# A change to a kernel

A Trainium2 kernel in Tile. Each change is traced through the code before it is run; then its result is given, and at the end why.

## The inputs

From the reference program:

~~~python
D_MODEL = 1024
BATCH = 1
SEQ = 256
DEPTH = 2
HEAD_DIM = 64
HEADS_A = 8
HEADS_B = 8
HEADS_C = 8
WIDTH = HEADS_A * HEAD_DIM
N_BRANCH = 3
ROPE_DIM = HEAD_DIM // 4
ROPE_THETA = 500000.0
MOBA_BLOCK = 256
MOBA_TOPK = 3
MOBA_Q_CHUNK = 32
IDX_HEADS = 8
IDX_DIM = 64
DSA_TOPK_MAX = 256
Q_BLOCK = 128
RMS_EPS = 1e-6
SECTION_SIZES = (
    WIDTH, WIDTH, WIDTH, WIDTH,
    WIDTH, WIDTH, WIDTH, WIDTH,
    WIDTH, WIDTH, WIDTH, WIDTH,
    IDX_HEADS * IDX_DIM, IDX_DIM, IDX_HEADS,
    HEADS_C,
    N_BRANCH * D_MODEL,
)
D_IN = sum(SECTION_SIZES)
SPLIT_POINTS = tuple(int(v) for v in np.cumsum(SECTION_SIZES)[:-1])
kernel_name = "hybrid_moba_dsa_fox_gated_trunk"
_drawn_inputs = setup_inputs
def setup_inputs(seed: int = 0) -> dict:
    key = jax.random.key(seed)
    ks = jax.random.split(key, 8)
    x = jax.random.normal(ks[0], (BATCH, SEQ, D_MODEL), jnp.float32)
    norm_gain = 1.0 + 0.05 * jax.random.normal(ks[1], (DEPTH, D_MODEL), jnp.float32)
    w_in = jax.random.normal(ks[2], (DEPTH, D_MODEL, D_IN), jnp.float32) * D_MODEL ** -0.5
    forget_bias = 3.0 + 0.5 * jax.random.normal(ks[3], (DEPTH, HEADS_C), jnp.float32)
    w_branch = jax.random.normal(ks[4], (DEPTH, N_BRANCH, WIDTH, D_MODEL), jnp.float32) * WIDTH ** -0.5
    w_out = jax.random.normal(ks[5], (DEPTH, D_MODEL, D_MODEL), jnp.float32) * (0.5 * D_MODEL ** -0.5)
    final_gain = 1.0 + 0.05 * jax.random.normal(ks[6], (D_MODEL,), jnp.float32)
    return {"x": x, "norm_gain": norm_gain, "w_in": w_in, "forget_bias": forget_bias,
            "w_branch": w_branch, "w_out": w_out, "final_gain": final_gain}
def setup_inputs(seed=0):
    import zlib
    import numpy as np
    out = dict(_drawn_inputs(seed))
    spreads = {}
    factors = {'norm_gain': 4.025}
    for name, (base, spread) in spreads.items():
        noise = np.random.default_rng([zlib.crc32(name.encode()), seed]).standard_normal(out[name].shape)
        drawn = base * np.exp(spread * noise) if base else spread * noise
        out[name] = __import__('jax').numpy.asarray(drawn.astype(out[name].dtype))
    for name, factor in factors.items():
        out[name] = (out[name] * factor).astype(out[name].dtype)
    return out
~~~

## The kernel

This version passes the check below. Parts that the changes do not touch are left out, as marked.

~~~python
from contextlib import ExitStack
import numpy as np
import concourse.bass as bass
import concourse.tile as tile
from concourse import mybir
from concourse._compat import with_exitstack
F32 = mybir.dt.float32
F32R = mybir.dt.float32r
AF = mybir.ActivationFunctionType
ALU = mybir.AluOpType
L = 2
S = 256
D = 1024
DIN = 9808
W = 512
KC = D // 128
EPS = 1e-6
MASKED = 1e30
FLOOR = -3.0e38
TAKEN = -3.3e38
COL = dict(qa=0, ka=512, va=1024, ga=1536, qb=2048, kb=2560, vb=3072, gb=3584,
           qc=4096, kc=4608, vc=5120, gc=5632, qi=6144, ki=6656, mg=6736)
NR = {"a": 0, "b": 1, "c": 2}
C_ID, C_UT, C_MASK, C_ROPE, C_TOK, C_FB, C_END = 0, 128, 256, 512, 1024, 1088, 1152
ATANH = (2.0, 0.666663146821, 0.400249102795, 0.279606027472, 0.281783350867)
SWAP = list(range(8, 16)) + list(range(0, 8)) + list(range(16, 32))
R_RING = 6
R_RAW = 4
MOVING = {("V", 0): 192, ("V", 1): 256, ("C", 0): 192, ("C", 1): 320, ("O", 0): 192, ("O", 1): 320}
TAIL = {"ACT": 95.0, "DVE": 85.0, "POOL": 0.0, "PE": 0.0, "SP": 0.0}
STEP = 24.0
SPLIT_LEAD = 2.0
MARGIN = 200.0
QK_MARGIN = 1000.0
WARM = 12
MTH = 8
NC1 = 4
LAND = 1200.0
X1_KEY = -94.7
NORM_KEY = (-50, -46)
W_KEY = (-50, 0.5)
PARTS = ((0, 1), (1, 2), (2, 4), (4, 8))
NB1 = 2
UNIT_ORDER = ((6, 1), (3, 1), (3, 2), (2, 1), (1, 2), (1, 1))
EARLY = 1.5
HT_KEY = (-50, 0.5)
BANKS = ("proj", "s", "t", "o")
def constants(forget_bias):
    c = np.zeros((128, C_END), np.float32)
    i = np.arange(128)
    c[:, C_ID:C_ID + 128] = np.eye(128)
    c[:, C_UT:C_UT + 128] = i[:, None] <= i[None, :]
    diag = np.where(i[None, :] <= i[:, None], 0.0, MASKED)
    c[:, C_MASK + 128:C_MASK + 256] = diag
    inv = np.power(np.float32(500000.0), -np.arange(0, 16, 2, dtype=np.float32) / np.float32(16))
    ang = np.arange(S, dtype=np.float32)[None, :] * inv.astype(np.float32)[:, None]
    cos, sin = np.cos(ang).astype(np.float32), np.sin(ang).astype(np.float32)
    ct = np.ones((128, S), np.float32)
    st = np.zeros((128, S), np.float32)
    for b in (0, 64):
        ct[b:b + 8] = cos
        ct[b + 8:b + 16] = cos
        st[b:b + 8] = -sin
        st[b + 8:b + 16] = sin
    c[:, C_ROPE:C_ROPE + 256] = ct
    c[:, C_ROPE + 256:C_ROPE + 512] = st
    for t in range(2):
        cs, sn = cos[:, t * 128:(t + 1) * 128].T, sin[:, t * 128:(t + 1) * 128].T
        c[:, C_TOK + 16 * t:C_TOK + 16 * t + 16] = np.concatenate([cs, cs], 1)
        c[:, C_TOK + 32 + 16 * t:C_TOK + 48 + 16 * t] = np.concatenate([-sn, sn], 1)
    c[:, C_FB:C_FB + 8 * L] = forget_bias.reshape(1, 8 * L)
    return c
SHIFT = {
    22: -4, 23: -6, 25: -1.5, 28: -2, 29: -4, 32: -1, 34: -1, 35: -4.5, 47: -0.5, 71: -4, 72: -4.5, 82: -4, 90: -4,
    91: -4, 100: -8, 224: -4, 226: -6, 231: -6, 274: -2.5, 315: -6, 321: 1, 330: -1, 338: -1, 339: -4, 340: -1,
    341: -3, 342: 0.5, 343: -2.5, 345: -1, 348: -2, 351: 1, 375: -2, 377: -3, 382: -1, 396: 1, 399: -2, 436: 1,
    448: -2, 455: -4, 476: -4, 478: -4, 479: -4, 482: -7.5, 484: -7.5, 487: -4, 490: -1, 492: -2, 499: -3, 520: -1,
    524: -0.5, 525: -1, 528: -6, 533: -3, 536: -2, 541: -4.5, 545: -0.5, 576: -11.5, 578: -1, 581: -0.5, 618: -1,
    632: -2, 641: -1, 652: -2, 653: 2, 654: -4, 661: -2, 681: -0.5, 688: -5, 767: -1, 797: -1, 842: 2, 873: 2,
    883: -1, 885: -1, 887: -1, 888: -1, 898: -2, 961: -1, 964: -1, 967: -2, 974: -2, 1081: -2, 1087: 1, 1142: -2,
    1151: 1, 1175: -1, 1191: -1, 1215: 1, 1224: -2, 1229: -0.5, 1235: -4.5, 1241: -4, 1244: -2, 1290: -5,
    1292: -0.5, 1323: -6, 1327: -6.5, 1342: -2, 1356: 2, 1364: 1, 1368: -2, 1372: -1.5, 1374: -1, 1375: -2,
    1376: -2, 1379: 2, 1380: -2, 1402: -2, 1436: -1, 1451: -0.5, 1466: -1, 1715: 1, 1722: -1, 1726: 2, 1737: -1,
    1738: -7, 1749: 2, 1755: 1, 1763: 1, 1767: -2, 1768: 2, 1781: 2, 1787: -2, 1811: -1, 1816: -2, 1822: 1,
    1830: -1, 1832: 2, 1833: -2, 1835: -1, 1852: -1, 1856: -1, 1881: -0.5, 1953: 1, 1992: -5, 1998: -2, 2000: -2,
    2001: -0.5, 2004: -4, 2006: -4, 2007: -1, 2009: -2, 2013: -1, 2018: -1, 2038: -1, 2039: -8.5, 2040: -6,
    2043: -5, 2044: -8, 2046: -4, 2048: -2, 2049: -0.5, 2050: -1, 2051: -0.5, 2052: 1.5, 2056: -4, 2059: -3.5,
    2082: -4, 2106: -4, 2121: -1.5, 2131: -4, 2140: -2, 2145: -2, 2160: -0.5, 2166: -4, 2210: -2, 2279: 1, 2336: -2,
    2350: 2, 2413: 2, 2475: 2, 2488: -1, 2495: -1, 2594: -2, 2739: -2, 2743: -1, 2744: -2, 2748: 2, 2749: -2,
    2751: -1, 2768: 2, 2789: -2, 2791: 1, 2794: -2.5, 2795: 1, 2804: -5, 2811: 2, 2833: -2, 2837: -1, 2839: -3,
    2842: -2, 2851: -4, 2862: -5, 2876: -4, 2881: -2, 2889: -5, 2890: 2, 2950: -5, 2951: -1, 2954: -3, 2955: -3,
}
CUR = [""]
PLAN_T = [0]
PREV = {}
class Tok:
    def __init__(self):
        self.w, self.r = [], []
class Buf(Tok):
    def __init__(self, tag):
        super().__init__()
        self.tag, self.left, self.slot, self.end = tag, 0, None, 0.0
        self.no, self.last = None, None
# ... lines 104 to 106 left out
class Plan:
    def __init__(self):
        self.ops, self.tags, self.made, self.taken = [], {}, {}, {}
    def tag(self, name, tiles):
        self.tags[name] = [[0.0, t] for t in tiles]
# ... lines 112 to 141 left out
    def seen(d, e):
        if d.eng == e == "PE":
            return d.end
        if d.eng == "SP":
            return d.done + d.lag
        return d.done + (1500.0 if e == "SP" else 200.0 if d.eng == "PE" else 79.0 if e == "POOL" else 33.0)
    def run(self, slack):
        free, last = {"SP": 1700.0}, {}
# ... lines 150 to 225 left out
def t_act(n, ps):
    return (51.0 if ps else 94.0) + n / 1.2
def t_dve(n):
    return 68.0 + n / 0.96
def t_dve2(n):
    return 68.0 + n / 1.92
def t_pool(n):
    return 735.0
def t_mm(n):
    return (0.4414 if n < 512 else 0.4506) * n + 0.35
@with_exitstack
def hybrid_trunk(ctx, tc, x, w_in, w_branch, w_out, final_gain, consts, out):
    nc = tc.nc
    PE, ACT, DVE, POOL = nc.tensor, nc.scalar, nc.vector, nc.gpsimd
    pool = ctx.enter_context(tc.tile_pool(name="sb", bufs=1))
    psum = ctx.enter_context(tc.tile_pool(name="ps", bufs=1, space=bass.MemoryType.PSUM))
    ctx.enter_context(tc.manual_schedule())
    plan = Plan()
    def tag(name, n, shape, dt=F32):
        plan.tag(name, [pool.tile(shape, dt, name=f"{name}{i}") for i in range(n)])
    def ptag(name, n):
        plan.tag(name, [psum.tile([128, 512], F32, name=f"{name}{i}") for i in range(n)])
    def T(b):
        return b.slot[1]
    def pe(fn, cost, reads, writes, key, name="", margin=0.0, touch=()):
        o = plan.op([("PE", cost, fn)], reads, writes, key, 0.0, name, touch)
        o.margin = margin
        return o
    def act(fn, n, ps, reads, writes, key, name="", extra=0.0, touch=(), half=False):
        o = plan.op([("ACT", t_act(n, ps) + extra, fn)], reads, writes, key, 0.0, name, touch)
        o.half = half
    def dve(fn, n, reads, writes, key, name="", cost=None, touch=(), port=False, half=False):
        o = plan.op([("DVE", cost or t_dve(n), fn)], reads, writes, key, 0.0, name, touch)
        o.port, o.half = port, half
    def gps(fn, n, reads, writes, key, name="", cost=None):
        return plan.op([("POOL", cost or t_pool(n), fn)], reads, writes, key, 0.0, name)
    def dma(fn, nbytes, reads, writes, key, name="", lag=1900.0):
        return plan.op([("SP", nbytes / 330.0, fn)], reads, writes, key, lag, name)
    wh = [pool.tile([128, 1152], F32R, name=f"wh{i}") for i in range(R_RING)]
    fz = pool.tile([128, 6, 16], F32, name="fz")
    wl = [pool.tile([128, 1152], F32R, name=f"wl{i}") for i in range(R_RING)]
    ncs = pool.tile([128, 2, 8], F32, name="ncs")
    csum = pool.tile([128, 2, 8], F32, name="csum")
    V = [pool.tile([128, 2, 8, 128], F32R, name=f"v{i}") for i in range(2)]
    qs = [[pool.tile([128, S], F32R, name=f"q{p}{i}") for i in range(3)] for p in "hxy"]
    widx = pool.tile([128, 2, 8], F32, name="widx")
    hTh = pool.tile([128, KC, S], F32R, name="hTh")
    hTl = pool.tile([128, KC, S], F32R, name="hTl")
    og = [[pool.tile([128, 4, S], F32R, name=f"og{i}{p}") for p in "hl"] for i in range(2)]
    NBD = 3
    bd = [[pool.tile([128, 2, S], F32R, name=f"bd{i}{p}") for p in "hl"] for i in range(NBD)]
    pts = [pool.tile([128, 2, 384], F32R, name=f"pt{p}") for p in "hl"]
    cst = pool.tile([128, C_END], F32, name="cst")
    ident = cst[:, C_ID:C_ID + 128]
    ut = cst[:, C_UT:C_UT + 128]
    def causal(n):
        return cst[:, C_ROPE - n:C_ROPE]
    tok_t = [cst[:, C_TOK + 32 * i:C_TOK + 32 * i + 32].rearrange("p (t c) -> p t c", t=2) for i in range(2)]
    rope_t = (cst[:, C_ROPE:C_ROPE + 256], cst[:, C_ROPE + 256:C_ROPE + 512])
    ones = pool.tile([128, 128], F32, name="ones")
    xg = pool.tile([128, D + 128], F32, name="xg")
    gT = xg[:, D:D + L * KC].rearrange("p (l k) -> p l k", l=L)
    xs = [xg, pool.tile([128, D], F32, name="x1")]
    tmp6 = pool.tile([128, 1536], F32, name="tmp6")
    acc = pool.tile([128, KC, S], F32, name="acc")
    isc = pool.tile([128, 384], F32, name="isc")
    selb = pool.tile([128, 384], F32, name="selb")
    wf = pool.tile([128, S], F32, name="wf")
    cT = wf[:, :]
    half = pool.tile([128, 1], F32, name="half")
    small = pool.tile([128, 2, 4], F32, name="small")
    fsum = pool.tile([128, 2, 5], F32, name="fsum")
    kt = pool.tile([128, 2, 80], F32, name="kt")
    k_id, k_rope, k_gT, k_bdz, k_cst, k_wf, k_widx, k_lf, k_cs = (Tok() for _ in range(9))
    k_kt, k_kr = [Tok() for _ in range(2)], Tok()
    k_cT, k_row = Tok(), [Tok() for _ in range(6)]
    k_isc = [Tok() for _ in range(2)]
    k_selb = [Tok() for _ in range(2)]
    k_tmp = [Tok() for _ in range(2)]
    k_sq = [[Tok() for _ in range(5)] for _ in range(2)]
    k_x = [[Tok() for _ in range(2)] for _ in range(2)]
    k_ss = [[Tok() for _ in range(3)] for _ in range(2)]
    k_hT = [[[Tok() for _ in range(KC)] for _ in range(2)] for _ in range(2)]
    k_V = [[[Tok() for _ in range(2)] for _ in range(4)] for _ in range(2)]
    k_og = [[[Tok() for _ in range(4)] for _ in range(2)] for _ in range(2)]
    k_acc = [Tok() for _ in range(KC)]
    tag("raw", R_RAW, [128, 2048])
    plan.tag("wh", wh)
    plan.tag("wl", wl)
    plan.tag("qx", qs[1])
    plan.tag("qy", qs[2])
    plan.tag("qh", qs[0])
    plan.tag("pth", pts[:1])
    plan.tag("ptl", pts[1:])
    plan.tag("bd", bd)
    for nm, n, cols, dt in (("rsh", 2, S, F32), ("rr", 3, S, F32),
                            ("th", 1, S, F32), ("g", 2, S, F32), ("e", 4, 384, F32), ("st", 8, 8, F32),
                            ("fb", 2, 384, F32), ("ot", 2, S, F32), ("t8", 4, 8, F32), ("mth", MTH, S, F32)):
        tag(nm, n, [128, cols], dt)
    kr = pool.tile([128, 2, 2, 16], F32, name="kr")
    ptag("proj", 3)
    ptag("s", 2)
    ptag("t", 2)
    ptag("o", 1)
    chunks, pieces = {}, {}
    def shifted(kind, l):
        at = MOVING[kind, l]
        return [slice((at - base) % 512 // 4, (at - base) % 512 // 4 + 1024) for base in (128, 0)]
    def piece(key, ckey, ap, cshape, sel, shape, k, at=(slice(0, 1024), slice(0, 1024))):
        if key in pieces:
            return pieces[key]
        if ckey not in chunks:
            c = chunks[ckey] = Buf("raw")
            ca, cb = cshape
            def load():
                c.v = T(c)[:, :ca * cb].rearrange("p (a b) -> p a b", a=ca)
                nc.sync.dma_start(c.v, ap)
            dma(load, 512 * ca * cb * (1 if cb >= 128 else 2), [], [c], k - 12, f"dma {ckey}")
        c = chunks[ckey]
        a, b = shape
        p = pieces[key] = (Buf("wh"), Buf("wl"))
        def hi():
            p[0].v = T(p[0])[:, at[0]][:, :a * b].rearrange("p (a b) -> p a b", a=a)
            ACT.activation(p[0].v, sel(c.v), AF.Copy)
        def lo():
            p[1].v = T(p[1])[:, at[1]][:, :a * b].rearrange("p (a b) -> p a b", a=a)
            DVE.tensor_tensor(p[1].v, sel(c.v), p[0].v.bitcast(F32), op=ALU.subtract)
        act(hi, a * b, False, [c], [p[0]], k - SPLIT_LEAD, f"hi {key}")
        dve(lo, a * b, [c, p[0]], [p[1]], k - SPLIT_LEAD, f"lo {key}", port=True)
        return p
    def win_b(l, c0, i, k):
        src = w_in[l][:, c0:c0 + 256].rearrange("(k p) c -> p k c", p=128)
        return piece(("B", l, c0, i), ("B", l, c0), src, [8, 256],
                     lambda r: r[:, :, i * 128:(i + 1) * 128], [8, 128], k)
    def rows_a(kind, w, l, c0, i, k):
        src = w[l][(i // 2) * 512:(i // 2 + 1) * 512, c0:c0 + 512].rearrange("(k p) c -> p k c", p=128)
        a = (i % 2) * 2
        return piece((kind, l, c0, i), (kind, l, c0, i // 2), src, [4, 512], lambda r: r[:, a:a + 2, :], [2, 512], k,
                     shifted("O" if kind == "O" else "V", l))
    def wbr(l, n, j, k):
        src = w_branch[l][n][:, (j // 2) * 256:(j // 2 + 1) * 256].rearrange("(k p) c -> p k c", p=128)
        return piece(("Y", l, n, j // 2), ("Y", l, n, j // 2), src, [4, 256], lambda r: r, [4, 256], k)
    def split_to(hi, lo, src, n, ps, reads, wh, wl, key, scale=None, name=""):
        if scale is None:
            act(lambda: ACT.activation(hi(), src(), AF.Copy), n, ps, reads, [wh], key, name)
            dve(lambda: DVE.tensor_tensor(lo(), src(), hi().bitcast(F32), op=ALU.subtract), n,
                reads + [wh], [wl], key, name, port=not ps)
        else:
            act(lambda: ACT.activation(hi(), src(), AF.Copy, scale=scale), n, ps, reads, [wh], key, name)
            dve(lambda: DVE.scalar_tensor_tensor(lo(), src(), scale, hi().bitcast(F32), op0=ALU.mult,
                                                 op1=ALU.subtract), n, reads + [wh], [wl], key, name, port=not ps)
    def mm_ops(o, terms, cost, writes, key, name, first, last):
        n = len(terms)
        def emit():
            for i, (a, b, _) in enumerate(terms):
                PE.matmul(o(), a(), b(), start=first and i == 0, stop=last and i == n - 1)
        reads = list({id(r): r for t in terms for r in t[2]}.values())
        pe(emit, cost * n, reads, writes, key, name)
    units = [0]
    def unit(name):
        units[0] += 1
        return units[0] - 1
    hT_all = [[t for tl in k_hT[p] for t in tl] for p in range(2)]
    def unit_b(name, get, npart=128):
        u = unit(name)
        p = get(u)
        ps = Buf("proj")
        o = lambda: T(ps)[:npart, :S]
        his = [(lambda k=k: p[0].v[:, k], lambda k=k, h=h: h[:, k], [p[0]] + hT_all[i])
               for k in range(KC) for i, h in enumerate((hTh, hTl))]
        los = [(lambda k=k: p[1].v[:, k], lambda k=k: hTh[:, k], [p[1]] + hT_all[0]) for k in range(KC)]
        g, i, j = [], 0, 0
        for nh, nl in UNIT_ORDER:
            g += his[i:i + nh] + los[j:j + nl]
            i, j = i + nh, j + nl
        n = UNIT_ORDER[0][0]
        for a, b in ((0, n), (n, 12), (12, 18), (18, 24)):
            mm_ops(o, g[a:b], t_mm(256), [ps], u, name, a == 0, b == 24)
        return u, ps
    def unit_a(name, gets, t, ah, al, ra, c=0, n=512):
        u = unit(name)
        ps = Buf("proj")
        o = lambda: T(ps)[:, :n]
        for i in range(4):
            p = gets[i](u)
            g = []
            for k in (2 * i, 2 * i + 1):
                wh = lambda p=p, k=k: p[0].v[:, k % 2, c:c + n]
                g += [(lambda k=k: ah(k, t), wh, [p[0]] + ra[0](k)), (lambda k=k: al(k, t), wh, [p[0]] + ra[1](k))]
            for k in (2 * i, 2 * i + 1):
                wl = lambda p=p, k=k: p[1].v[:, k % 2, c:c + n]
                g += [(lambda k=k: ah(k, t), wl, [p[1]] + ra[0](k))]
            mm_ops(o, g, t_mm(n), [ps], u, name, i == 0, i == 3)
        return u, ps
    def rope(ps, key, np_=128):
        c, s = rope_t
        sh, r = Buf("rsh"), Buf("rr")
        a = lambda: T(ps)[:np_, :S]
        dve(lambda: DVE.stream_shuffle(T(sh)[:np_], a(), SWAP), S, [ps], [sh], key, "rope")
        gps(lambda: POOL.tensor_tensor(T(sh)[:np_], T(sh)[:np_], s[:np_], op=ALU.mult), S, [k_rope], [sh], key, "rope")
        dve(lambda: DVE.tensor_tensor(T(r)[:np_], a(), c[:np_], op=ALU.mult), S, [ps, k_rope], [r], key, "rope")
        gps(lambda: POOL.tensor_tensor(T(r)[:np_], T(r)[:np_], T(sh)[:np_], op=ALU.add), S, [sh], [r], key, "rope")
        return r
    def new_bd():
        b = Buf("bd")
        return b, [[Tok(), Tok(), Tok()] for _ in range(2)]
    HD = D // 2
# ... lines 433 to 447 left out
    def rstd(t, key, early):
        if not early:
            dve(lambda: DVE.scalar_tensor_tensor(small[:, t, 2:3], small[:, t, 0:1], EPS, small[:, t, 1:2], op0=ALU.add,
                                                 op1=ALU.add), 1, [k_ss[t][0], k_ss[t][1]], [k_ss[t][2]], key, "mean", 90.0)
        gps(lambda: POOL.tensor_tensor(small[:, t, 3:4], small[:, t, 2:3], half, op=ALU.pow), 0, [], [k_ss[t][2]],
            key, "rstd", 560.0)
    def scaled(i, src, t, reads, key):
        r = small[:, t, 3:4]
        o = tmp6[:, i * HD:(i + 1) * HD]
        if i == 0:
            act(lambda: ACT.activation(o, src, AF.Copy, scale=r), HD, False, reads + [k_ss[t][2]], [k_tmp[i]], key,
                "norm", 93.0)
        else:
            dve(lambda: DVE.tensor_scalar(o, src, r, None, op0=ALU.mult), HD, reads + [k_ss[t][2]], [k_tmp[i]], key,
                "norm", t_dve2(HD) + 61.0)
        return o
    def norm_to_hT(l, t, key, keys=None):
# ... lines 465 to 481 left out
        for b in range(KC // step):
# ... lines 483 to 485 left out
            def tr(b=b, ps=ps):
                for k in range(step):
                    c = b * step + k
                    PE.transpose(T(ps)[:, k * 128:(k + 1) * 128], tmp6[:, c * 128:(c + 1) * 128], ident)
            pe(tr, 110.0 * step, [k_tmp[b * step // 4], k_id] + parts[b:b + 1], [ps], key, "hT")
            for k in range(step):
                c = b * step + k
                sl = (slice(None), c, slice(t * 128, (t + 1) * 128))
                src = lambda ps=ps, k=k: T(ps)[:, k * 128:(k + 1) * 128]
                g = gT[:, l, c:c + 1]
                act(lambda sl=sl, src=src, g=g: ACT.activation(hTh[sl], src(), AF.Copy, scale=g), 128, True,
                    [ps, k_gT], [k_hT[0][t][c]], key, "hT", 93.0)
            for k in range(step):
                c = b * step + k
                sl = (slice(None), c, slice(t * 128, (t + 1) * 128))
                src = lambda ps=ps, k=k: T(ps)[:, k * 128:(k + 1) * 128]
                g = gT[:, l, c:c + 1]
# ... lines 503 to 519 left out
    def final_mean(t, key):
        s = lambda i: fsum[:, t, i:i + 1]
        dve(lambda: DVE.scalar_tensor_tensor(s(3), s(0), EPS, s(1), op0=ALU.add, op1=ALU.add), 1, k_sq[t][:2], [k_sq[t][3]],
            key, "mean", 90.0)
        return s(3)
    def final_norm(t, out_rows, key, parts):
# ... lines 526 to 534 left out
        A, B, C = slice(0, c), slice(c, e), slice(e, D)
# ... lines 536 to 548 left out
    def gate_rows(heads, writes, key):
        def load():
            for hd in heads:
                j = hd % 6
                nc.sync.dma_start(tmp6[:, j * S:(j + 1) * S], cT[hd::8, :].unsqueeze(1).to_broadcast([16, 8, S]))
        dma(load, 512 * S * len(heads), [k_cT], writes, key, "rows")
    def write_q(src, n_ps, key, scale=None, name="q"):
        q = Buf("qh"), Buf("qx"), Buf("qy")
        up, dn = slice(0, 64), slice(64, 128)
        split_to(lambda: T(q[0]), lambda: T(q[2]), src[0], S, n_ps, [src[1]], q[0], q[2], key, scale, name)
        kx = [Tok(), Tok()]
# ... lines 560 to 567 left out
    def scores(q, k, ktoks, key, margin=MARGIN, shared=False):
# ... lines 569 to 571 left out
        def go():
            qh, x = T(q[0]), [T(q[1]), T(q[2])]
            kh, kl = T(k)
            for o, sl, n in ((T(s0)[:, :256], slice(0, 128), 128), (T(s1), slice(128, 256), 256)):
                PE.matmul(o.rearrange("p (h c) -> p h c", h=2), qh[:, sl], kl[:, :, :n], start=True, stop=False)
                for h in range(2):
                    PE.matmul(o[:, h * n:(h + 1) * n], x[h][:, sl], kh[:, 0 if shared else h, :n], start=False, stop=h == 1)
        pe(go, 811.0, [q[0], q[1], q[2], k] + kx + kt, [s0, s1], key, "qk", margin)
        return s0, s1
    class Pair:
        def __init__(self, mixer, p, vi, oi):
            self.mixer, self.p, self.vi, self.oi = mixer, p, vi, oi
        def ev_q(self, ps, key):
            key -= EARLY
            if self.mixer == "c":
                self.q = write_q((lambda: T(ps)[:, :S], ps), True, key, -0.125)
            else:
                r = rope(ps, key)
                self.q = write_q((lambda: T(r), r), False, key, -0.125)
        def ev_k(self, ps, key):
            self.k, self.kt = new_bd()
            src = ps if self.mixer == "c" else rope(ps, key - EARLY)
            write_bd(src, self.k, self.kt, key - EARLY, self.mixer == "c")
            self.attend(key + 1)
        def ev_g(self, ps, key):
            th = Buf("th")
            g = self.g = Buf("g")
            key -= EARLY
            act(lambda: ACT.activation(T(th), T(ps)[:, :S], AF.Tanh, scale=0.5), S, True, [ps], [th], key, "g")
            dve(lambda: DVE.scalar_tensor_tensor(T(g), T(th), 1.0, T(ps)[:, :S], op0=ALU.add, op1=ALU.mult), S,
                [th, ps], [g], key, "g")
            if hasattr(self, "o"):
                self.gated()
# ... lines 605 to 620 left out
        def attend(self, key):
# ... lines 622 to 640 left out
                    def on_act(t=t, a=a, n=n, e=e, st=st):
                        ACT.activation(T(e)[:, a:a + n], T(e)[:, a:a + n], AF.Copy, scale=T(st)[:, 4 + t:5 + t])
                    def on_dve(t=t, a=a, n=n, e=e, st=st):
                        DVE.tensor_scalar(T(e)[:, a:a + n], T(e)[:, a:a + n], T(st)[:, 4 + t:5 + t], None, op0=ALU.mult)
# ... lines 645 to 650 left out
            for h in range(2):
                ps = Buf("t")
                def tr(h=h, ps=ps):
                    for i in range(3):
                        PE.transpose(T(ps)[:, i * 128:(i + 1) * 128], T(es[h])[:, i * 128:(i + 1) * 128], ident)
                pe(tr, 334.0, ke[h] + [k_id], [ps], key, "pT", MARGIN, touch=[es[h]])
                src = lambda ps=ps: T(ps)[:, :384]
# ... lines 658 to 663 left out
            def av():
                a, b = slice(0, 256), slice(256, 384)
                for h in range(2):
                    hd = 2 * self.p + h
                    ov = T(o)[:, h * S:(h + 1) * S]
                    PE.matmul(ov, v[:, 0, hd], T(ph)[:, h, a], start=h == 0, stop=False)
                    PE.matmul(ov[:, 128:], v[:, 1, hd], T(ph)[:, h, b], start=False, stop=h == 1)
                    PE.matmul(ov[:64, 128:], v[:, 1, hd, :64], T(pl)[:, h, b], start=False, stop=False, skip_group_check=h == 1)
                    PE.matmul(ov[:64], v[:, 0, hd, :64], T(pl)[:, h, a], start=False, stop=h == 1, skip_group_check=h == 1)
            kv = [t for p in k_V[self.vi] for t in p]
            pe(av, 700.0, kv + [ph, pl] + [t for h in kp for t in h], [o], key, "av", MARGIN)
# ... lines 675 to 677 left out
        def gated(self):
# ... lines 679 to 681 left out
            for h in range(2):
                r = slice(64 * h, 64 * h + 64)
                act(lambda r=r, h=h: ACT.activation(T(t)[r], T(o)[64:, h * S:(h + 1) * S], AF.Copy), S, True,
                    [o], [kt[h]], key, "og", touch=[t], half=True)
# ... lines 686 to 693 left out
    def write_bd(src, b, toks, key, ps, shared=False):
        up, dn = slice(0, 64), slice(64, 128)
        if not shared:
            act(lambda: ACT.activation(T(b)[0], T(src)[:, :S].unsqueeze(1).to_broadcast([128, 2, S]), AF.Copy), 2 * S, ps, [src],
# ... lines 698 to 701 left out
        for h, o in enumerate((up, dn)):
            g, x = (0, up) if shared else (h, o)
            s = lambda x=x: T(src)[x, :S]
            hi = lambda x=x, g=g: T(b)[0][x, g]
            lo = lambda o=o, h=h: T(b)[1][o, h]
            if not (shared and h):
                y = dn if x is up else up
                act(lambda hi=hi, y=y, g=g: ACT.activation(T(b)[0][y, g], hi().bitcast(F32), AF.Copy), S, False, [toks[g][0]],
                    [toks[g][1]], key, "bd", touch=[b], half=True)
            dve(lambda hi=hi, lo=lo, s=s: DVE.tensor_tensor(lo(), s(), hi().bitcast(F32), op=ALU.subtract), S,
                [src, k_bdz, toks[g][0]], [toks[h][2]], key, "bd", touch=[b], port=not ps, half=True)
    def index_keys(key):
# ... lines 714 to 719 left out
        ps = Buf("t")
        def tr():
            for t in range(2):
                PE.transpose(T(ps)[:64, t * 128:(t + 1) * 128], kt[:, t, :64], ident)
        pe(tr, 130.0, k_kt + [k_id], [ps], key, "kT", MARGIN)
        b, toks = new_bd()
        write_bd(ps, b, toks, key, True, shared=True)
        return b, toks
    def forget(l, key):
# ... lines 729 to 732 left out
        def pre():
            DVE.tensor_tensor(z, kt[:, :, 72:80], fb, op=ALU.add)
            DVE.scalar_tensor_tensor(na, z, -1.0, z, op0=ALU.mult, op1=ALU.min)
# ... lines 736 to 750 left out
        def cum():
            PE.matmul(T(cs)[:, :16], ut, lf.rearrange("p t c -> p (t c)"), start=True, stop=False)
            PE.matmul(T(cs)[:, 8:16], ones, lf[:, 0], start=False, stop=True)
        pe(cum, 400.0, [k_lf, k_cst], [cs], key + 10, "csum", MARGIN)
        w = lambda: T(cs)[:, :16].rearrange("p (t c) -> p t c", t=2)
# ... lines 756 to 760 left out
        def tr2():
            for t in range(2):
                PE.transpose(T(pt)[:, t * 128:(t + 1) * 128], wf[:, t * 128:(t + 1) * 128], ident)
        pe(tr2, 225.0, [k_rep, k_id], [pt], key + 10, "cT", MARGIN)
        act(lambda: ACT.activation(cT, T(pt)[:, :S], AF.Copy), S, True, [pt], [k_rep, k_cT], key + 10, "cT")
    def index_scores(p, ps, kb, ktoks, key):
        r = rope(ps, key)
        q = write_q((lambda: T(r), r), False, key, name="qi")
        s0, s1 = scores(q, kb, ktoks, key + 1, QK_MARGIN, True)
        base = (p % 2) * 768
        rel = [tmp6[:, base:base + 256], tmp6[:, base + 256:base + 768]]
        act(lambda: ACT.activation(rel[0], T(s0)[:, :256], AF.Relu), 256, True, [s0], [k_tmp[p % 2]], key + 1, "relu")
        act(lambda: ACT.activation(rel[1], T(s1), AF.Relu), 512, True, [s1], [k_tmp[p % 2]], key + 1, "relu")
# ... lines 774 to 809 left out
    def unit_m(l, n, j, gates):
        c0 = COL["mg"] + n * D + (j // 2) * 256
        u, ps = unit_b(f"m{n}{j}", lambda k: win_b(l, c0, j % 2, k))
        if n == 0:
            act(lambda: ACT.activation(acc[:, j], T(ps)[:, :S], AF.Tanh, scale=0.5), S, True, [ps], [k_acc[j]], u - EARLY, "mth")
            return
        th = gates[n, j] = Buf("mth")
        act(lambda: ACT.activation(T(th), T(ps)[:, :S], AF.Tanh, scale=0.5), S, True, [ps], [th], u - EARLY, "mth")
    def merged(j):
        v = V[j // 4].rearrange("p t h c -> p (t h c)")
        i = j % 4
        return [v[:, (2 * i + p) * S:(2 * i + p + 1) * S] for p in range(2)]
    k_mg = [k_V[j // 4][j % 4] for j in range(KC)]
    def unit_y(l, n, j, oi, gates, rank):
        u = unit(f"y{n}{j}")
        p = wbr(l, n, j, u)
        ps = Buf("proj")
        gh, gl = og[oi]
        cs = slice((j % 2) * 128, (j % 2) * 128 + 128)
        o = lambda: T(ps)[:, :S]
        g = []
# ... lines 831 to 835 left out
        for a in (0, 6):
            mm_ops(o, g[a:a + 6], t_mm(256), [ps], u, f"y{n}{j}", a == 0, a == 6)
        ac = acc[:, j]
        if rank == 0:
            dve(lambda: DVE.scalar_tensor_tensor(ac, ac, 1.0, T(ps)[:, :S], op0=ALU.add, op1=ALU.mult), S,
                [ps], [k_acc[j]], u - EARLY, "y")
            return
        th = gates[n, j]
        t = th
        dve(lambda: DVE.scalar_tensor_tensor(T(t), T(t), 1.0, T(ps)[:, :S], op0=ALU.add, op1=ALU.mult), S,
            [ps], [t], u - EARLY, "y")
        plan.op([("DVE", t_dve(S), lambda: DVE.tensor_tensor(ac, ac, T(t), op=ALU.add)),
                 ("POOL", t_pool(S), lambda: POOL.tensor_tensor(ac, ac, T(t), op=ALU.add))], [t], [k_acc[j]], u, 0.0, "y").port = True
        if rank == 2:
            h, lo = merged(j)
            kh, kl = k_mg[j]
            split_to(lambda: h, lambda: lo, lambda: ac, S, False, [k_acc[j]], kh, kl, u, 0.5, "mg")
    DVE.memset(ones, 1.0)
    DVE.memset(half, -0.5)
    ACT.activation(fsum[:, 0, 0:1], ones[:, 0:1], AF.Copy)
    warm = plan.tags["t"][0][1]
    for _ in range(WARM):
        PE.matmul(warm[:, :128], ones, ones, start=True, stop=True)
    xr = (x[:, :D + L * KC], x[:, D + L * KC:])
    orr = out.rearrange("b (t p) d -> (b t) p d", p=128)
    def load(dst, src, n, writes, key, name, lag=1900.0):
        dma(lambda: nc.sync.dma_start(dst, src), n, [], writes, key, name, lag)
    for a, b, w in ((0, HD, [k_x[0][0]]), (HD, D + L * KC, [k_x[0][1], k_gT])):
        load(xs[0][:, a:b], xr[0][:, a:b], 512 * (b - a), w, -102 + a / HD, "x0", LAND)
    def identity():
        POOL.memset(ident, 0.0)
        POOL.affine_select(out=ident, in_=ident, compare_op=ALU.not_equal, fill=1.0, base=0, pattern=[[-1, 128]],
                           channel_multiplier=1)
    gps(identity, 0, [], [k_id], -98, "ident", 900.0)
    def late_loads():
        for i in range(2):
            load(xs[1][:, i * HD:(i + 1) * HD], xr[1][:, i * HD:(i + 1) * HD], 512 * HD, [k_x[1][i]], X1_KEY + 0.01 * i, "x1", LAND)
        load(cst[:, C_ROPE:], consts[:, C_ROPE:], 512 * 640, [k_rope], -12 + 1.5, "rope")
        load(cst[:, C_UT:C_ROPE], consts[:, C_UT:C_ROPE], 512 * 384, [k_cst], -12 + 2.5, "cst")
    late_loads()
    dve(lambda: DVE.memset(isc, 0.0), 384, [], [k_isc[0], k_isc[1]], 0.5, "zero")
    for b in bd:
        for t in b[1:]:
            z = t.rearrange("p h c -> p (h c)")
            plan.op([(e, c, lambda z=z, f=f, a=a: f(z[:, a:a + 256], isc[:, :256]))
                     for e, c, f in (("DVE", t_dve2(256), DVE.tensor_copy),) for a in (0,)],
                    [k_isc[0], k_isc[1]], [k_bdz], 1.0, 0.0, "zero")
            dve(lambda z=z: DVE.tensor_copy(z[:, 256:], isc[:, :256]), 256, [k_isc[0], k_isc[1]], [k_bdz], 1.0, "zero",
                t_dve2(256))
    hA = (lambda k, t: hTh[:, k, t * 128:(t + 1) * 128], lambda k, t: hTl[:, k, t * 128:(t + 1) * 128])
    mA = (lambda k, t: merged(k)[0][:, t * 128:(t + 1) * 128], lambda k, t: merged(k)[1][:, t * 128:(t + 1) * 128])
    def v_units(l, m, vi):
        gets = [lambda k, i=i: rows_a("A", w_in, l, COL["v" + m], i, k) for i in range(4)]
        for t in range(2):
            ra = [lambda k, p=p, t=t: [k_hT[p][t][k]] for p in range(2)]
            u, ps = unit_a(f"v{m}{t}", gets, t, hA[0], hA[1], ra)
            v_out(ps, t, vi, [ps], u)
    def v_out(ps, t, vi, deps, key, h0=0, nh=8):
        hi, lo = V[vi][:, t, h0:h0 + nh, :64], V[vi][:, t, h0:h0 + nh, 64:]
        n = nh * 64
        src = lambda: T(ps)[:, :n].rearrange("p (h c) -> p h c", h=nh)
        kv = [k for i in (2 * t, 2 * t + 1) for k in k_V[vi][i]]
        act(lambda: ACT.activation(hi, src(), AF.Copy), n, True, deps, kv, key, "v", touch=[ps])
        dve(lambda: DVE.tensor_tensor(lo, src(), hi.bitcast(F32), op=ALU.subtract), n, deps, kv, key, "v", touch=[ps])
    def first_v():
        us, at = [unit("va0"), unit("va1")], shifted("V", 0)
        ps = [Buf("proj"), Buf("proj")]
        left, done = [24, 24], [[], []]
        raws = [Buf("raw"), Buf("raw")]
        for i in range(KC):
            c = raws[i // 4]
            if i % 2 == 0:
                ph, pl = Buf("wh"), Buf("wl")
            v = lambda b, w, i=i: T(b)[:, at[w]][:, (i % 2) * 512:(i % 2 + 1) * 512]
            rv = lambda c=c, i=i: T(c)[:, (i % 4) * 512:(i % 4 + 1) * 512]
            src = w_in[0][i * 128:(i + 1) * 128, COL["va"]:COL["va"] + 512]
            kr, kh, kl = Tok(), Tok(), Tok()
            plan.op([("SP", 512 * 512 / 330.0, lambda rv=rv, src=src: nc.sync.dma_start(rv(), src))], [], [kr], -95 + 0.2 * i, LAND,
                    f"dma va{i}", touch=[c])
            key = W_KEY[0] + W_KEY[1] * i
            if i:
                key = max(key, HT_KEY[0] + HT_KEY[1] * (i - 0.5))
            plan.op([("ACT", t_act(512, False), lambda v=v, rv=rv, ph=ph: ACT.activation(v(ph, 0), rv(), AF.Copy)),
                     ("DVE", t_dve2(512), lambda v=v, rv=rv, ph=ph: DVE.tensor_copy(v(ph, 0), rv()))],
                    [kr], [kh], key, 0.0, f"hi va{i}", touch=[c, ph])
            dve(lambda v=v, rv=rv, ph=ph, pl=pl: DVE.tensor_tensor(v(pl, 1), rv(), v(ph, 0).bitcast(F32), op=ALU.subtract),
                512, [kr, kh], [kl], key + 0.05, f"lo va{i}", touch=[c, ph, pl], port=True)
            for t in range(2):
                for w, h, kw, kx, n in ((ph, hA[0], kh, 0, 0), (ph, hA[1], kh, 1, 0), (pl, hA[0], kl, 0, 1)):
                    def emit(t=t, w=w, h=h, i=i, v=v, n=n):
                        left[t] -= 1
                        PE.matmul(T(ps[t]), h(i, t), v(w, n), start=left[t] == 23, stop=left[t] == 0)
                    k = Tok()
                    done[t].append(k)
                    pe(emit, t_mm(512), [kw, k_hT[kx][t][i]], [k], us[t] - 10, f"va{t}", touch=[ps[t], w])
        for t in range(2):
            v_out(ps[t], t, 0, done[t], us[t])
    def va_units(l, vi):
        fine = False
        us, at = [unit(f"vc{h}{t}") for h in "lr" for t in range(2)], shifted("C", l)
        def rows(raw, c, n, k0, k1, key):
            tok = Tok()
            src = w_in[l][k0 * 128:k1 * 128, c:c + n].rearrange("(k p) c -> p k c", p=128)
            dst = lambda: T(raw)[:, :8 * n].rearrange("p (k c) -> p k c", k=8)[:, k0:k1]
            plan.op([("SP", 512 * n * (k1 - k0) * (1 if n >= 128 else 2) / 330.0, lambda: nc.sync.dma_start(dst(), src))], [],
                    [tok], key, 1900.0, f"dma va{c}", touch=[raw])
            return tok
        def split(p, n, w, c, x0, x1, raw, cols, k0, reads, toks, key):
            dst = lambda i: T(p[i])[:, at[i]][:, :n * w].rearrange("p (k c) -> p k c", k=n)[:, x0:x1, c:c + cols]
            src = lambda: T(raw)[:, :8 * cols].rearrange("p (k c) -> p k c", k=8)[:, k0 + x0:k0 + x1]
            m = (x1 - x0) * cols
            ways = [("ACT", t_act(m, False), lambda: ACT.activation(dst(0), src(), AF.Copy))]
            if fine:
                ways.append(("DVE", t_dve2(m), lambda: DVE.tensor_copy(dst(0), src())))
            plan.op(ways, reads + [k_hT[1][0][KC - 1]], toks[0], key, 0.0, "hi va", touch=[raw, p[0]])
            dve(lambda: DVE.tensor_tensor(dst(1), src(), dst(0).bitcast(F32), op=ALU.subtract), m, reads + toks[0], toks[1],
                key + 0.5, "lo va", touch=[raw, *p], port=True)
        for side, (w, slots) in enumerate(((256, ((0, 4), (4, 8))), (336, ((0, 3), (3, 6), (6, 8))))):
            u = us[2 * side:2 * side + 2]
            ps = [Buf("proj"), Buf("proj")]
            left, done = [24, 24], [[], []]
            raw = Buf("raw")
            parts = (((0, 2), (2, 4), (4, 8)), slots)[side] if fine else ((0, 8),)
            kr = {}
            for i, (a, b) in enumerate(parts):
                tok = rows(raw, COL["vc"] + 256 * side, 256, a, b, VA_DMA[side][i] if fine else u[0] - 12)
                kr.update({x: tok for x in range(a, b)})
            if side:
                rk = Buf("raw")
                kk = rows(rk, COL["ki"], 80, 0, 8, VA_DMA[2] if fine else u[0] - 12)
            for i, (a, b) in enumerate(slots):
                p, n = [Buf("wh"), Buf("wl")], b - a
                tk = [[Tok() for _ in range(n)] for _ in range(2)]
                hk = VA_HI[2 * side + i] if fine else u[0] - SPLIT_LEAD
                for x0, x1 in ((0, 2), (2, 4)) if fine and not side and not i else ((0, n),):
                    split(p, n, w, 0, x0, x1, raw, 256, a, list({id(kr[a + x]): kr[a + x] for x in range(x0, x1)}.values()),
                          [tk[0][x0:x1], tk[1][x0:x1]], hk)
                kt2 = [[Tok()], [Tok()]]
                if side:
                    split(p, n, w, 256, 0, n, rk, 80, a, [kk], kt2, hk)
                for t in range(2):
                    for wi, hi in ((0, 0), (0, 1), (1, 0)):
                        for js in [(x,) for x in range(n)] if fine and not side and not i else (range(n),):
                            def emit(t=t, wi=wi, hi=hi, js=js, p=p, n=n, a=a, w=w, ps=ps, left=left):
                                for x in js:
                                    left[t] -= 1
                                    PE.matmul(T(ps[t])[:, :w], hA[hi](a + x, t), T(p[wi])[:, at[wi]][:, :n * w].rearrange(
                                        "p (k c) -> p k c", k=n)[:, x], start=left[t] == 23, stop=left[t] == 0)
                            k = Tok()
                            done[t].append(k)
                            pe(emit, len(js) * (t_mm(w) + 4.6), [tk[wi][x] for x in js] + (kt2[wi] if side else []) +
                               [k_hT[hi][t][a + x] for x in js], [k], u[t] - (10 if fine else 0), f"v{side}{t}", touch=[ps[t], p[wi]])
            for t in range(2):
                v_out(ps[t], t, vi, done[t], u[t], 4 * side, 4)
                if side:
                    act(lambda t=t, ps=ps: ACT.activation(kt[:, t], T(ps[t])[:, 256:336], AF.Copy), 80, True, done[t], [k_kt[t]],
                        u[t], "kt", touch=[ps[t]])
        return us[3]
    def pair_unit(l, m, pr, kind, p):
        c0 = COL[kind + m] + (p // 2) * 256
        u, ps = unit_b(f"{kind}{m}{p}", lambda k: win_b(l, c0, p % 2, k))
        getattr(pr, "ev_" + kind)(ps, u)
    def mixer(l, m, vi, oi):
        prs = [Pair(m, p, vi, oi) for p in range(4)]
        return [lambda kind=kind, p=p: pair_unit(l, m, prs[p], kind, p)
                for hf in range(2) for kind in ("qkg" if hf else "qgk") for p in (2 * hf, 2 * hf + 1)]
    def m_of(l, n, gates, js):
        return [lambda j=j: unit_m(l, n, j, gates) for j in js]
    def y_of(l, n, oi, rank, gates, js):
        return [lambda j=j: unit_y(l, n, j, oi, gates, rank) for j in js]
    def between(main, fill, first=0):
        main = [main[i:i + 2] for i in range(0, len(main), 2)]
        fill = [fill[i:i + 2] for i in range(0, len(fill), 2)]
        r, n = [], len(main) - first
        for i, f in enumerate(main):
            r += f
            if i >= first:
                for g in fill[(i - first) * len(fill) // n:(i - first + 1) * len(fill) // n]:
                    r += g
        return r
    def alternate(a, b):
        r = []
        for i in range(0, max(len(a), len(b)), 2):
            r += a[i:i + 2] + b[i:i + 2]
        return r
    k_fg = Tok()
    for t in range(2):
        norm_to_hT(0, t, NORM_KEY[t], HT_KEY if t == 0 else None)
    for l in range(L):
        gates = {}
        if l == 0:
            first_v()
        else:
            v_units(l, "a", 0)
        u = va_units(l, 1)
        kb, ktoks = index_keys(u)
        forget(l, u + 1)
        def index_unit(p):
            u, ps = unit_b(f"qi{p}", lambda k: win_b(l, COL["qi"] + (p // 2) * 256, p % 2, k))
            index_scores(p, ps, kb, ktoks, u)
            if p == 3:
                select(u + 3, 2.0)
        first = [lambda p=p: index_unit(p) for p in range(4)] + mixer(l, "a", 0, 0)
        for f in between(first, m_of(l, 0, gates, range(8)) + m_of(l, 2, gates, range(NC1))):
            f()
        gate_rows(range(2), k_row + k_tmp, units[0] - 12)
        for f in between(m_of(l, 2, gates, range(NC1, NC1 + 2)) + mixer(l, "c", 1, 1),
                         alternate(y_of(l, 0, 0, 0, gates, range(8)), m_of(l, 2, gates, range(NC1 + 2, 8))), 1):
            f()
        v_units(l, "b", 0)
        for f in between(mixer(l, "b", 0, 0), alternate(y_of(l, 2, 1, 1, gates, range(8)), m_of(l, 1, gates, range(NB1)))):
            f()
# ... lines 1048 to 1054 left out
        for hh in range(2):
            gets = [lambda k, i=i: rows_a("O", w_out, l, hh * 512, i, k) for i in range(4)]
            for t in range(2):
                ra = [lambda k, p=p: [k_mg[k][p]] for p in range(2)]
                cols = [(0, 256), (256, 256)] if last and hh + t == 2 else [(0, 512)]
                for i, (c, n) in enumerate(cols):
                    u, ps = unit_a(f"o{hh}{t}", gets, t, mA[0], mA[1], ra, c, n)
                    c += hh * 512
# ... lines 1063 to 1067 left out
                if last and hh == 1:
                    final_norm(t, orr[t], u - 4, 1 + len(cols))
                elif hh == 1:
                    norm_to_hT(l + 1, t, u - 2)
    PLAN_T.append(plan)
    PLAN_T[0] = plan.run({"PE": 0.0, "ACT": 0.0, "DVE": 0.0})
_INS = ['x', 'norm_gain', 'w_in', 'forget_bias', 'w_branch', 'w_out', 'final_gain']
_OUTS = [((1, 256, 1024), 'float32')]
def kernel(**inputs):
# ... lines 1077 to 1084 left out
    for name, a in feed.items():
        arrays[f"in_{name}_dram"] = a
        args.append(nc.dram_tensor(f"in_{name}_dram", a.shape, mybir.dt.from_np(a.dtype), kind="ExternalInput").ap())
    for i, (shape, dtype) in enumerate(_OUTS):
        dt = mybir.dt.from_np(np.dtype(dtype))
        args.append(nc.dram_tensor(f"out_{i}_dram", shape, dt, kind="ExternalOutput").ap())
# ... lines 1091 to 1095 left out
~~~

## The check

Each version is built for the chip and then run in the instruction-level simulator with its race detector on. The run must end, and the outputs must be finite and agree with the reference within bounds. A version can fail by a data race, a semaphore race, a deadlock, NaN or inf, wrong values, a read of memory that it has not written, or a refusal by the build. The simulator fills memory that was never written with NaN and refuses most reads of bytes that still belong to an earlier tile. Tile gives a tile its slot at its first write; tiles of one tag take their slots in the order in which the code first writes them, while other ready work may be reordered; a deadlock over slots is found when the kernel is built.

## Change 1, to the kernel above

~~~diff
--- before.py
+++ after.py
@@ -26,7 +26,7 @@
 SWAP = list(range(8, 16)) + list(range(0, 8)) + list(range(16, 32))
 R_RING = 6
 R_RAW = 4
-MOVING = {("V", 0): 192, ("V", 1): 256, ("C", 0): 192, ("C", 1): 320, ("O", 0): 192, ("O", 1): 320}
+MOVING = {"V": (192, 192), "C": (128, 0), "CK": (384, 384), "O": (128, 128)}
 TAIL = {"ACT": 95.0, "DVE": 85.0, "POOL": 0.0, "PE": 0.0, "SP": 0.0}
 STEP = 24.0
 SPLIT_LEAD = 2.0
@@ -328,9 +328,9 @@
     ptag("t", 2)
     ptag("o", 1)
     chunks, pieces = {}, {}
-    def shifted(kind, l):
-        at = MOVING[kind, l]
-        return [slice((at - base) % 512 // 4, (at - base) % 512 // 4 + 1024) for base in (128, 0)]
+    def shifted(kind):
+        at = MOVING[kind]
+        return [slice((a - base) % 512 // 4, (a - base) % 512 // 4 + 1024) for a, base in zip(at, (128, 0))]
     def piece(key, ckey, ap, cshape, sel, shape, k, at=(slice(0, 1024), slice(0, 1024))):
         if key in pieces:
             return pieces[key]
@@ -361,7 +361,7 @@
         src = w[l][(i // 2) * 512:(i // 2 + 1) * 512, c0:c0 + 512].rearrange("(k p) c -> p k c", p=128)
         a = (i % 2) * 2
         return piece((kind, l, c0, i), (kind, l, c0, i // 2), src, [4, 512], lambda r: r[:, a:a + 2, :], [2, 512], k,
-                     shifted("O" if kind == "O" else "V", l))
+                     shifted("O" if kind == "O" else "V"))
     def wbr(l, n, j, k):
         src = w_branch[l][n][:, (j // 2) * 256:(j // 2 + 1) * 256].rearrange("(k p) c -> p k c", p=128)
         return piece(("Y", l, n, j // 2), ("Y", l, n, j // 2), src, [4, 256], lambda r: r, [4, 256], k)
@@ -898,7 +898,7 @@
         act(lambda: ACT.activation(hi, src(), AF.Copy), n, True, deps, kv, key, "v", touch=[ps])
         dve(lambda: DVE.tensor_tensor(lo, src(), hi.bitcast(F32), op=ALU.subtract), n, deps, kv, key, "v", touch=[ps])
     def first_v():
-        us, at = [unit("va0"), unit("va1")], shifted("V", 0)
+        us, at = [unit("va0"), unit("va1")], shifted("V")
         ps = [Buf("proj"), Buf("proj")]
         left, done = [24, 24], [[], []]
         raws = [Buf("raw"), Buf("raw")]
@@ -932,7 +932,7 @@
             v_out(ps[t], t, 0, done[t], us[t])
     def va_units(l, vi):
         fine = False
-        us, at = [unit(f"vc{h}{t}") for h in "lr" for t in range(2)], shifted("C", l)
+        us, ats = [unit(f"vc{h}{t}") for h in "lr" for t in range(2)], [shifted("C"), shifted("CK")]
         def rows(raw, c, n, k0, k1, key):
             tok = Tok()
             src = w_in[l][k0 * 128:k1 * 128, c:c + n].rearrange("(k p) c -> p k c", p=128)
@@ -941,7 +941,7 @@
                     [tok], key, 1900.0, f"dma va{c}", touch=[raw])
             return tok
         def split(p, n, w, c, x0, x1, raw, cols, k0, reads, toks, key):
-            dst = lambda i: T(p[i])[:, at[i]][:, :n * w].rearrange("p (k c) -> p k c", k=n)[:, x0:x1, c:c + cols]
+            dst = lambda i: T(p[i])[:, ats[w > 256][i]][:, :n * w].rearrange("p (k c) -> p k c", k=n)[:, x0:x1, c:c + cols]
             src = lambda: T(raw)[:, :8 * cols].rearrange("p (k c) -> p k c", k=8)[:, k0 + x0:k0 + x1]
             m = (x1 - x0) * cols
             ways = [("ACT", t_act(m, False), lambda: ACT.activation(dst(0), src(), AF.Copy))]
@@ -979,7 +979,7 @@
                             def emit(t=t, wi=wi, hi=hi, js=js, p=p, n=n, a=a, w=w, ps=ps, left=left):
                                 for x in js:
                                     left[t] -= 1
-                                    PE.matmul(T(ps[t])[:, :w], hA[hi](a + x, t), T(p[wi])[:, at[wi]][:, :n * w].rearrange(
+                                    PE.matmul(T(ps[t])[:, :w], hA[hi](a + x, t), T(p[wi])[:, ats[side][wi]][:, :n * w].rearrange(
                                         "p (k c) -> p k c", k=n)[:, x], start=left[t] == 23, stop=left[t] == 0)
                             k = Tok()
                             done[t].append(k)
~~~

### Trace

1. Hunks, in order.
   - `MOVING` becomes a table of (hi, lo) pairs keyed by "V", "C", "CK", "O".
   - `shifted(kind)` drops the layer and zips each pair with bases 128 and 0. It yields column slices of the `wh` and `wl` ring tiles, each `[128, 1152]`.
   - `rows_a` calls the new `shifted`, as does `first_v`.
   - `va_units` now holds `ats`, a list of two slice pairs.
   - `split` writes through `ats[w > 256][i]`.
   - `emit` in `va_units` reads through `ats[side][wi]`.
   - PSUM tags, DMAs and semaphores are not edited.

2. Slices by number, from `(a - base) % 512 // 4`.
   - "V" (192,192): hi 64//4 = 16, so 16:1040. Lo 192//4 = 48, so 48:1072.
   - "C" (128,0): hi 0:1024, lo 0:1024.
   - "CK" (384,384): hi 256//4 = 64, so 64:1088. Lo 384//4 = 96, so 96:1120.
   - "O" (128,128): hi 0:1024, lo 32:1056.
   
   All ends are at or below 1152, so no slice leaves its tile. The offsets count 4-byte elements, so every start is aligned to its dtype as the Trainium skill's SBUF page asks.

3. Do any callers still pass a layer, or use the removed `at`? `rows_a` passes one argument, `first_v` passes "V", and `va_units` passes "C" and "CK". `first_v` keeps its own `at`, and `v(b, w)` indexes it both for the writes (`v(ph, 0)`, `v(pl, 1)`) and for the matmul reads (`v(w, n)`). For tile i=0 the hi columns are 16:528, for i=1 they are 528:1040. Reader and writer share one function, which closes `first_v`.

4. `piece` writes `T(p[0])[:, at[0]][:, :a * b]` and stores the view as `p[0].v`. `unit_a` reads `p[0].v[:, k % 2, c:c + n]`. The reader uses the stored view, so changing V and O offsets moves both together. With a·b = 1024 the slice is filled exactly.

5. Writer in `va_units`. `split(p, n, w, ...)` has `w` as a parameter, so its deferred lambda `dst` sees the value of its own call.
   - Side 0: w = 256, `w > 256` is False, index 0, so hi and lo are both written at 0:1024 (n = 4, 4·256 = 1024).
   - Side 1: w = 336, True, index 1. For n = 3 the extent is 1008: hi 64:1072, lo 96:1104. The ki columns 256:336 of each chunk are filled by the second `split`.
   
   The bool index is legal on a Python list.

6. Reader in `va_units`. `emit(t=t, wi=wi, hi=hi, js=js, p=p, n=n, a=a, w=w, ps=ps, left=left)` binds ten names by default. The new expression is `ats[side][wi]`, and `side` is not among them. When is `emit` called? It is handed to `pe`, which stores it in the op as `("PE", cost, fn)`. It calls `T(ps[t])`, which is `b.slot[1]`, and `Buf` starts with `slot = None`. At this point in the trace no slot has been given, so the call must come later. `plan.run(...)` at the very end of `hybrid_trunk` is the only visible point of emission; most of its body is left out. Even the explicit defaults for `p`, `w`, `ps` and `left` presuppose such late calls.

7. What is `side` by then? It is the loop variable of `for side, (w, slots) in enumerate(...)`, local to `va_units`. The loop ends with side = 1, and nothing rewrites it. Every `emit` of that call, including the side-0 ones, evaluates `ats[1]`, the CK pair. The `w` default still gives 256 for side 0.

8. Side 0, layer 0, first slot (a=0, n=4), by hand.
   - wi = 0, x = 0: weights written in columns 0:256, read at 64:320. That is 192 columns of k=0 shifted left, then 64 columns of k=1.
   - x = 1: written 256:512, read 320:576.
   - x = 3: written 768:1024, read 832:1088. Columns 1024:1088 are outside this piece's writes.
   - wi = 1, x = 3: written 768:1024, read 864:1120. Columns 1024:1120 are outside.
   
   The second slot (a=4) is the same. Side 1 reads `ats[1]` as intended, x = 2 hi being 736:1072, matching its writer.

9. Can an earlier occupant have filled those tail columns? `wh` and `wl` are each six tiles allocated once. Before side 0 of layer 0 the ring is used by `first_v`: hi ends at 1040, lo at 1072. Default pieces end at 1024. Even if a side-1 CK piece had been placed there, hi ends at 1072 and lo at 1104. No layer-0 writer reaches hi 1072:1088 or lo 1104:1120. So whichever slot the hidden scheduler gives, never-written bytes are read. The read stays within the 1152-column tile, so it is not out of bounds.

10. Effect. The simulator fills those bytes with NaN. They are moving-operand columns, so the output columns fed by them, the last 64 of `T(ps[t])[:, :256]` and more for lo, become NaN. `v_out` then copies them to `V[1]` through `hi` and `lo`, and `av` carries them to the mixer output. The remaining columns would be finite but wrong, because each mixes channels shifted by 64 or 96.

11. Does anything fail earlier? The matmul shapes remain [128,128] by [128,256] into one PSUM bank, and the dtype is unchanged, so no build refusal appears. The tokens still make each matmul group wait for all its chunk writes. The tail bytes have no concurrent writer shown, so no race stands out. The tail was never another tile's data, so the refusal for an earlier tile's bytes does not apply.

12. Forecast: the late-bound `side` is certain on every schedule. It makes side-0 matmuls read unwritten, NaN-filled columns in layer 0. The NaN is expected to be met first, ahead of the shifted finite values. A report naming the unwritten read itself is the nearest alternative.

Verdict before the run: it produces NaN or inf (chance of passing: 3 in 100).

### Result

The version read memory that it had not written, or went out of bounds.

~~~text
RuntimeError: Attempt to read data for sbuf tensor wh4_67 (id: 10) accessed memory that's partially uninitialized
~~~

## Trying a fix

Step 6 found it: `emit` reads `ats[side][wi]` with `side` unbound, so side-0 matmuls use the CK offsets. The message's `wh4_67` is a `wh` ring tile, its "partially uninitialized" bytes step 8's tail columns. A repair can fix `side` per `emit`; a default does so beside the ten others.

~~~diff
--- before.py
+++ after.py
@@ -977,5 +977,5 @@
                     for wi, hi in ((0, 0), (0, 1), (1, 0)):
                         for js in [(x,) for x in range(n)] if fine and not side and not i else (range(n),):
-                            def emit(t=t, wi=wi, hi=hi, js=js, p=p, n=n, a=a, w=w, ps=ps, left=left):
+                            def emit(t=t, wi=wi, hi=hi, js=js, p=p, n=n, a=a, w=w, ps=ps, left=left, side=side):
                                 for x in js:
                                     left[t] -= 1
~~~

With `side` bound at definition, side 0 reads `ats[0]` and side 1 reads `ats[1]`, the same pairs that `split` picks by `w > 256`, so every matmul column has been written. The largest slice end, 1120, fits in 1152. `split` takes `w` as a parameter and needs no mending. The remaining risk is a second fault hidden by the first, such as an offset the build refuses; none is visible in the printed lines. Chance of passing: 94 in 100.

The patched version passed the check.

The run confirms that binding `side` cures the fault: each side's matmuls read the columns that `split` wrote, and no second fault showed. The patch adds no ordering and gives up no part of the change; the new "C" and "CK" offsets stay. The printed lines show no other place to mend. The patched version was not run on a chip, and the run tests the two sides together, neither alone.

## Why change 1 failed

The rule is Python's late binding, which the code shows: a closure looks up a loop variable when it is called, unless a default, or a parameter such as `w` of `split`, holds its value. The refusal of unwritten bytes is the simulator's. The passing kernel had one `at` per call of `va_units`, which no loop changed, so late evaluation was harmless there. A chip would be harmed too (not run): every side-0 weight slice is read 64 or 96 columns off, so `V[1]` would be wrong.

The trace in hindsight. The trace found the cause, but the predicted form of the failure was not what came. Steps 6 and 7 decided it, with the column count in steps 8 and 9, and these hold.

Step 12 is false in this: "The NaN is expected to be met first". The simulator refused the read itself, so no NaN was reported. Step 10's spread of NaN to `V[1]` and `av` was never reached in the run.

Step 6 inferred late emission from `T(ps[t])` with `run` mostly left out. Both results agree with it: the failing version was refused, and the patched version, which differs only in the default `side=side`, passed.

To carry over. When an index inside a deferred closure is changed from a per-call value to one that varies with a loop, check that its value is bound per iteration, by a default or by a function's parameter, and recount the columns read against those written when it is not.
